# A change to a kernel

A Trainium2 kernel in Tile. Each change is traced through the code before it is run; then its result is given, and at the end why.

## The inputs

From the reference program:

~~~python
D_MODEL = 1024
BATCH = 1
SEQ = 512
DEPTH = 1
CHUNK = 64
Q_BLOCK = 128
EPS = 1e-6
D_FF = 2816
N_MOD = 9
GDN_HEADS = 4
GDN_DK = 128
GDN_DV = 128
CONV_K = 4
MLA_HEADS = 4
MLA_NOPE = 128
MLA_ROPE = 64
MLA_V = 128
MLA_Q_LORA = 384
MLA_KV_LORA = 256
ROPE_BASE = 10000.0
GDN_WIDTH = GDN_HEADS * GDN_DV
MLA_WIDTH = MLA_HEADS * MLA_V
MIX_WIDTH = GDN_WIDTH + MLA_WIDTH
IN_SPLITS = (GDN_HEADS * GDN_DK,
             GDN_HEADS * GDN_DK,
             GDN_WIDTH,
             GDN_WIDTH,
             GDN_HEADS,
             GDN_HEADS,
             MLA_Q_LORA,
             MLA_KV_LORA,
             MLA_ROPE)
N_IN = sum(IN_SPLITS)
IN_OFFSETS = tuple(int(o) for o in np.cumsum(IN_SPLITS)[:-1])
kernel_name = "hybrid_gdn_mla_macaron_adaln_block"
~~~

The reference program's inputs, by name, type and shape:

~~~text
x: float32 [1, 512, 1024]
c: float32 [1, 1024]
positions: int32 [1, 512]
w_ada: float32 [1, 1024, 9216]
b_ada: float32 [1, 9216]
ffn1_w_in: float32 [1, 1024, 5632]
ffn1_w_out: float32 [1, 2816, 1024]
w_in: float32 [1, 1024, 2760]
gdn_conv_w: float32 [1, 4, 1536]
gdn_a_log: float32 [1, 4]
gdn_dt_bias: float32 [1, 4]
gdn_norm_w: float32 [1, 128]
mla_q_norm_w: float32 [1, 384]
mla_w_uq: float32 [1, 384, 768]
mla_kv_norm_w: float32 [1, 256]
mla_w_ukv: float32 [1, 256, 1024]
qkn_q_nope: float32 [1, 128]
qkn_q_rope: float32 [1, 64]
qkn_k_nope: float32 [1, 128]
qkn_k_rope: float32 [1, 64]
mla_out_norm_w: float32 [1, 128]
w_out: float32 [1, 1024, 1024]
ffn2_w_in: float32 [1, 1024, 5632]
ffn2_w_out: float32 [1, 2816, 1024]
~~~

## The kernel

This version passes the check below. Parts that the changes do not touch are left out, as marked.

~~~python
import math
from contextlib import contextmanager
import numpy as np
import concourse.bass as bass
import concourse.tile as tile
from concourse import mybir
from concourse.masks import make_identity
from concourse._compat import with_exitstack
F32 = mybir.dt.float32
F32R = mybir.dt.float32r
I32 = mybir.dt.int32
AF = mybir.ActivationFunctionType
ALU = mybir.AluOpType
AX = mybir.AxisListType
P = 128
NT = 512
D = 1024
KT = D // P
NB = NT // P
DFF = 2816
FT = DFF // P
# ... lines 22 to 27 stand in the diff
        for g in list(gens):
            if next(g, "end") == "end":
                gens.remove(g)
class Side:
    def __init__(self, wide=1):
        self.todo, self.open, self.wide, self.at = [], [], wide, 0
    def add(self, *gens):
        self.todo.extend(gens)
    def step(self, n=1):
        for _ in range(n):
            while len(self.open) < self.wide and self.todo:
                self.open.append(self.todo.pop(0))
            if not self.open:
                return
            self.at %= len(self.open)
            if next(self.open[self.at], "end") == "end":
                self.open.pop(self.at)
            else:
                self.at += 1
# ... lines 47 to 49 left out
class Rates:
    def __init__(self, sides, rates):
        self.sides, self.rates, self.at = sides, rates, 0
    def step(self, n=1):
        self.at += n
        for side, r in zip(self.sides, self.rates):
            side.step(int(self.at * r + .01) - int((self.at - n) * r + .01))
class Block:
    def __init__(self, ctx, tc, ins, out):
        self.ctx, self.tc, self.nc, self.ins, self.out = ctx, tc, tc.nc, ins, out
        self.cp = ctx.enter_context(tc.tile_pool(name="cp", bufs=1))
        self.sp = ctx.enter_context(tc.tile_pool(name="sp", bufs=4))
        self.wp = ctx.enter_context(tc.tile_pool(name="wp", bufs=4))
        self.slots = ctx.enter_context(tc.tile_pool(name="slots", bufs=56))
        self.late = None
        self.psa = ctx.enter_context(tc.tile_pool(name="psa", bufs=3, space=bass.MemoryType.PSUM))
        self.psb = ctx.enter_context(tc.tile_pool(name="psb", bufs=5, space=bass.MemoryType.PSUM))
        self.n = 0
        self.mod = {}
        self.specs, self.ready = [], []
        self.tabled = None
    def name(self, s):
        self.n += 1
        return f"{s}{self.n}"
    def slot(self, dt=F32, s="s", late=False):
        pool = self.slots if not (late and self.late) else self.late
        return pool.tile([P, NT], dt, tag="slot", name=self.name(s))
    def const(self, shape, dt=F32, s="c"):
        n = self.name(s)
        return self.cp.tile(shape, dt, tag=n, name=n)
    def small(self, w, s="m", bufs=4):
        return self.sp.tile([P, w], F32, tag=f"{s}{w}", name=self.name(s), bufs=bufs)
    def acc(self):
        return self.psa.tile([P, NT], F32, tag="a", name=self.name("pa"))
    def aux(self):
        return self.psb.tile([P, NT], F32, tag="b", name=self.name("pb"))
    def load(self, dst, src):
        return self.nc.sync.dma_start(dst, src)
    @contextmanager
    def traced(self):
        every = self.nc.cur_bb.bb.instructions
        last, found = every[-1], []
        yield found
        found += every[next(k for k in reversed(range(len(every))) if every[k] is last) + 1:]
    def follow(self, ins, name):
        self.tc.add_manual_dep(ins, name, mybir.DependencyInfo(
            mybir.DependencyClass.NoSync, mybir.DependencyReason.DATA), reason="issue order")
    @contextmanager
    def in_order(self):
        with self.traced() as block:
            yield
        self.ends = {}
        for i in block:
            if i.engine in self.ends:
                self.follow(i, self.ends[i.engine])
            self.ends[i.engine] = i.name
    @contextmanager
    def matmuls_in_order(self, after=None):
# ... lines 108 to 117 left out
    def behind(self):
        ends = self.ends
        with self.traced() as block:
            yield
        for i in block:
            if i.engine in ends:
                self.follow(i, ends[i.engine])
    def table(self, *args, **kw):
        ins = self.nc.scalar.activation(*args, **kw).ins
        if self.tabled:
            self.follow(ins, self.tabled)
        self.tabled = ins.name
    def rsqrt(self, v, n, y=None, t=None):
        nc = self.nc
        y = self.small(n, "ry", bufs=6) if y is None else y
# ... lines 133 to 140 left out
        for _ in range(3):
# ... lines 142 to 145 left out
    def split_w(self, raw, hi, lo):
        self.nc.scalar.copy(hi, raw)
        self.nc.vector.tensor_tensor(out=lo, in0=raw, in1=hi.bitcast(F32), op=ALU.subtract)
    def w_tiles(self):
        t = lambda dt, tag: self.wp.tile([P, 8, P], dt, tag=tag, name=self.name(tag))
        return t(F32, "wr"), t(F32R, "wh"), t(F32R, "wl")
    def unit(self, src, kts=8):
        raw, hi, lo = self.w_tiles()
        self.load(raw[:, :kts, :], src.rearrange("(k p) f -> p k f", p=P))
        self.split_w(raw[:, :kts, :], hi[:, :kts, :], lo[:, :kts, :])
        return hi, lo
    def unit_wide(self, src):
        raw, hi, lo = self.w_tiles()
        self.load(raw.rearrange("p (k e) f -> p k (e f)", k=4), src.rearrange("(k p) f -> p k f", p=P))
        self.split_w(raw, hi, lo)
        half = lambda w, e: w.rearrange("p (k e) f -> p k e f", k=4)[:, :, e, :]
        return [(half(hi, e), half(lo, e)) for e in range(2)]
    def unit_krab(self):
        w = self.ins["w_in"][0]
        raw, hi, lo = self.w_tiles()
        self.nc.gpsimd.memset(raw[:, :, 72:], 0.0)
        self.load(raw[:, :, 0:64], w[:, 2696:2760].rearrange("(k p) f -> p k f", p=P))
        self.load(raw[:, :, 64:72], w[:, 2048:2056].rearrange("(k p) f -> p k f", p=P))
        self.split_w(raw, hi, lo)
        return hi, lo
# ... lines 171 to 184 stand in the diff
        self.specs.append(self.unit_krab)
        for c0 in (512, 0, 1024, 1536):
            for h in range(4):
                cols(w, c0 + h * P)
# ... lines 189 to 195 stand in the diff
    def next_unit(self, ahead=1):
        self.prefetch(1 + ahead)
        return self.ready.pop(0)
    def mm3(self, out, wh, wl, xh, xl, start, stop):
        mm = self.nc.tensor.matmul
        mm(out, wh, xh, start=start, stop=False)
        mm(out, wh, xl, start=False, stop=False)
        mm(out, wl, xh, start=False, stop=stop)
    def dense(self, p, unit, xs, ts=slice(0, NT), k0=0, k1=KT, last=KT - 1, off=0):
        hi, lo = unit
        for k in range(k0, k1):
            xh, xl = xs[k + off]
            self.mm3(p[:, ts], hi[:, k, :], lo[:, k, :], xh[:, ts], xl[:, ts], k + off == 0, k + off == last)
    def setup(self):
        nc, ins = self.nc, self.ins
        self.vecs = self.slot(s="vecs")[:, :P]
        self.load(self.vecs[72:80, :], ins["c"].rearrange("o (t p) -> (o t) p", p=P))
        self.load(self.vecs[0:72, :], ins["b_ada"].rearrange("o (t p) -> (o t) p", p=P))
        xd = ins["x"][0]
        self.xtok = [[self.slot(s="xt") for _ in range(2)] for _ in range(NB)]
        for b in range(NB):
            for j in range(2):
                self.load(self.xtok[b][j], xd[b * P:(b + 1) * P, j * NT:(j + 1) * NT])
        self.ident = self.const([P, P], s="ident")
        make_identity(nc, self.ident)
        self.ones = self.const([P, P], s="ones")
        nc.gpsimd.memset(self.ones, 1.0)
        self.mhalf = self.const([P, 16], s="mhalf")
        nc.gpsimd.memset(self.mhalf, -0.5)
        nc.scalar.activation(self.small(1, "warm"), self.ones[:, 0:1], AF.Silu)
    def phase0(self):
        nc = self.nc
        xall = self.const([P, KT, NT], s="xT")
        self.xT = [xall[:, t, :] for t in range(KT)]
        ss = self.const([P, 2 * NB], s="ss")
# ... lines 231 to 233 left out
        self.sc = self.const([P, 8], s="sc")
        nc.scalar.activation(self.sc, pv[:, 72:80], AF.Silu)
        self.vT = self.const([P, 72], s="vT")
        nc.vector.tensor_copy(self.vT, pv[:, :72])
        self.sel4 = self.const([P, 1], s="sel4")
# ... lines 239 to 244 left out
        tiles = [(b, j) for b in range(NB) for j in range(2)]
# ... lines 246 to 263 left out
        def weights(kt):
            raw, hi, lo = loads[kt][1]
# ... lines 266 to 282 left out
        hh, hl = self.h[0]
        nc.scalar.activation(hh, t, AF.Identity, scale=self.c2[:, 0:1], bias=self.c1[:, 0:1])
# ... lines 285 to 289 left out
        for kt in range(KT):
            (hi, lo), (xh, xl) = w, self.h[kt]
            more = kt + 1 < KT
            if kt + 2 < KT:
                loads.append(self.phase0_load(kt + 2))
            if kt == 0:
                for j in range(6):
                    nc.tensor.matmul(pu[j], hi[:, j, :], xh, start=True, stop=False)
                rb = self.spread_diag(dg, NB)
            for j in range(6):
# ... lines 300 to 303 left out
                if j == 2 and more:
                    columns(kt + 1, *cols)
                    self.modulate([kt + 1], slice(0, NT), rb, self.c2, self.c1)
                    if kt == 0:
                        w = weights(kt + 1)
                if kt > 0:
                    self.mm3(pu[j], hi[:, j, :], lo[:, j, :], xh, xl, False, kt == KT - 1)
                else:
                    nc.tensor.matmul(pu[j], hi[:, j, :], xl, start=False, stop=False)
                    nc.tensor.matmul(pu[j], lo[:, j, :], xh, start=False, stop=False)
        return pu
    def phase0_load(self, kt):
        a1, win = self.ins["w_ada"][0], self.ins["ffn1_w_in"][0]
        a = self.p0.tile([P, KT, 2, P], F32, tag="ar", name=self.name("ar"))
        w = self.w_tiles()
        def ada():
            for m in range(2):
                self.load(a[:, :, m, :], a1[:, m * D + kt * P:m * D + (kt + 1) * P].rearrange("(k p) n -> p k n", p=P))
        ada()
        self.loaded = self.load(w[0][:, :6, :].rearrange("p (m j) f -> p m (j f)", m=2),
                  win[kt * P:(kt + 1) * P, :].rearrange("p (m f) -> p m f", m=2)[:, :, :384])
        return a, w
    def phase0_cols(self, kt, a):
        nc = self.nc
        pg = self.aux()
        for q in range(4):
            for e in range(2):
                kc = 2 * q + e
                nc.tensor.matmul(pg[32 * q:32 * q + 32, :256], self.sc[:, kc:kc + 1].to_broadcast([P, 32]),
                                 a[:, kc], start=(e == 0), stop=(e == 1), tile_position=(0, 32 * q))
        sg = self.slot(s="sg")[:, :256]
        nc.scalar.copy(sg, pg[:, :256])
# ... lines 336 to 341 stand in the diff
        nc = self.nc
        n = r.shape[1]
        dg = self.slot(s="dg")
        for i in range(n):
            nc.vector.tensor_scalar(out=dg[:, i * P:(i + 1) * P], in0=self.ident, scalar1=r[:, i:i + 1], scalar2=None,
                                    op0=ALU.mult)
        return dg
    def spread_diag(self, dg, n):
# ... lines 350 to 352 left out
        rb = self.slot(s="rb")
        nc.scalar.copy(rb[:, :n * P], pr[:, :n * P])
        return rb
    def modulate(self, kts, ts, rb, scale, shift):
        nc = self.nc
        w = ts.stop - ts.start
        def low(kt, t):
            hh, hl = self.h[kt]
            nc.vector.scalar_tensor_tensor(out=hl[:, ts], in0=t[:, :w], scalar=shift[:, kt:kt + 1],
                                           in1=hh[:, ts].bitcast(F32), op0=ALU.add, op1=ALU.subtract)
        last = None
        for kt in kts:
            t = self.slot(s="hm")
            nc.vector.scalar_tensor_tensor(out=t[:, :w], in0=self.xT[kt][:, ts], scalar=scale[:, kt:kt + 1], in1=rb[:, :w],
                                           op0=ALU.mult, op1=ALU.mult)
            nc.scalar.activation(self.h[kt][0][:, ts], t[:, :w], AF.Identity, bias=shift[:, kt:kt + 1])
            if last:
                low(*last)
            last = (kt, t)
        low(*last)
    def square_in(self, t, ts, acc):
        nc = self.nc
        w = ts.stop - ts.start
        if t == 0:
            nc.scalar.activation(acc[:, ts], self.xT[t][:, ts], AF.Square)
            return
        sq = self.slot(s="sq")
# ... lines 380 to 394 stand in the diff
        with self.matmuls_in_order(self.last_mm):
# ... lines 396 to 402 stand in the diff
                    drain(nb)
                    self.prefetch(1)
        return ps
    def colsum(self, sq):
        nc = self.nc
        n = sq.shape[1] // P
        pc = self.aux()
# ... lines 410 to 417 left out
    def ada_rest(self, groups, late=False):
        nc = self.nc
        a1 = self.ins["w_ada"][0]
        waiting = None
        def pair(kc, o):
            src = a1[kc * P:(kc + 2) * P, o:o + NT]
            if late:
                a = [self.slot(s="ar") for _ in range(2)]
                for e in range(2):
                    self.load(a[e], src[e * P:(e + 1) * P])
                return a
            a = self.early.tile([P, 2, NT], F32, tag="ar", name=self.name("ar"), bufs=3)
            self.load(a, src.rearrange("(k p) n -> p k n", p=P))
            return [a[:, e] for e in range(2)]
        for g in groups:
            accs = []
            for c in range(4 * g, min(4 * g + 4, 14)):
                acc = self.slot(s="aa") if late else self.early.tile([P, NT], F32, tag="aa", name=self.name("aa"), bufs=6)
                for kc in range(0, KT, 2):
                    for e, a in enumerate(pair(kc, 2 * D + c * NT)):
                        sc = self.sc[:, kc + e:kc + e + 1]
                        if kc + e == 0:
                            nc.vector.tensor_scalar(out=acc, in0=a, scalar1=sc, scalar2=None, op0=ALU.mult)
                        else:
                            nc.vector.scalar_tensor_tensor(out=acc, in0=a, scalar=sc, in1=acc, op0=ALU.mult, op1=ALU.add)
                    yield
                    if waiting and kc in (2, 4):
                        if next(waiting, "end") == "end":
                            waiting = None
                accs.append(acc)
            waiting = self.ada_columns(g, accs)
        yield
        yield
        for _ in waiting:
            yield
            yield
    def ada_columns(self, g, accs):
# ... lines 455 to 467 left out
        src = pt.rearrange("p (s q) -> p s q", s=4)[:, :, 0:32 * n:32]
        bias = self.vT[:, 16 + 16 * g:16 + 16 * g + 4 * n].rearrange("p (q s) -> p s q", s=4)
        nc.vector.tensor_tensor(out=col.rearrange("p (q s) -> p s q", s=4), in0=src, in1=bias, op=ALU.add)
        for h in range(n // 2):
            j = 2 + 2 * g + h
            part = col[:, 8 * h:8 * h + 8]
# ... lines 474 to 478 left out
    def glu(self, pg, pu, late=False):
        nc = self.nc
        s = self.slot(s="sg")
        nc.scalar.activation(s, pg, AF.Silu)
        a = self.slot(s="af")
        nc.vector.tensor_tensor(out=a, in0=s, in1=pu, op=ALU.mult)
        ah, al = self.slot(F32R, "ah", late), self.slot(F32R, "al", late)
        nc.scalar.copy(ah, a)
        nc.vector.tensor_tensor(out=al, in0=a, in1=ah.bitcast(F32), op=ALU.subtract)
        return ah, al
    def proj(self, p=None):
        u = self.next_unit()
        p = p or self.acc()
        self.dense(p, u, self.h)
        return p
    def late_enter(self, n):
        self.late_pool = self.tc.tile_pool(name="late", bufs=n)
        self.late = self.late_pool.__enter__()
    def late_exit(self):
        self.late_pool.__exit__(None, None, None)
        self.late = None
    def ffn1(self):
        with self.tc.tile_pool(name="p0", bufs=3) as self.p0:
            with self.in_order():
                pu = self.phase0()
        self.late_pool = self.tc.tile_pool(name="early", bufs=4)
        self.early = self.late_pool.__enter__()
        with self.behind():
            act = [self.glu(pu[f], pu[3 + f]) for f in range(3)]
        side, consts = Side(), Side()
        side.add(self.ada_rest((0, 1)))
        consts.add(self.mixer_consts())
        def units(f0, f1):
            for f in range(f0, f1):
                ps = []
                for _ in range(2):
                    u, p = self.next_unit(), self.acc()
                    for k in (0, 4):
                        self.dense(p, u, self.h, k0=k, k1=k + 4)
                    side.step()
                    ps.append(p)
                side.step(1)
                consts.step()
                act.append(self.glu(*ps, f >= 17))
        with self.behind():
            units(3, 6)
        units(6, 17)
        side.flush()
        self.late_exit()
# ... lines 528 to 542 stand in the diff
                u = units[i] if units else self.next_unit()
                if fine:
                    self.dense(p, u, act, ts, 0, 4, FT - 1, k0)
                    yield
# ... lines 547 to 575 stand in the diff
            drain(parts(last + 1, ha, units))
            self.new_h()
            na = self.norm_half(0, accum, norm)
            for i, _ in enumerate(parts(last + 1, hb, units, True)):
                if i in (1, 3, 4):
                    next(na, None)
                if i % 2:
                    self.prefetch(i // 2 + 1)
            for i, _ in enumerate(parts(last, hb)):
                drain(na)
                self.prefetch(3)
        return self.norm_half(1, accum, norm)
    def store(self, t, blocks):
        nc = self.nc
        b0, n = blocks[0], len(blocks)
        p = self.aux()
        for i, b in enumerate(blocks):
            nc.tensor.transpose(p[:, i * P:(i + 1) * P], self.xT[t][:, b * P:(b + 1) * P], self.ident)
        o = self.slot(s="o")
        nc.scalar.copy(o[:, :n * P], p[:, :n * P])
# ... lines 596 to 609 stand in the diff
        nc, ins = self.nc, self.ins
        cw = self.slot(s="cw")[:57, :P]
        pos_i = self.slot(I32, s="posi")[:NB, :P]
        vb = self.const([P, 136], s="vb")
        with self.tc.issue_after(self.loaded.ins):
            self.load(cw[:48, :], ins["gdn_conv_w"][0].rearrange("j (t p) -> (j t) p", p=P))
            self.load(pos_i, ins["positions"].rearrange("o (b p) -> (o b) p", p=P))
            row = 48
            self.vcol = {}
            for name, n in (("mla_q_norm_w", 3), ("mla_kv_norm_w", 2), ("gdn_norm_w", 1), ("qkn_q_nope", 1),
                            ("qkn_k_nope", 1), ("mla_out_norm_w", 1)):
                self.load(cw[row:row + n, :], ins[name].rearrange("o (t p) -> (o t) p", p=P))
# ... lines 622 to 624 left out
            for name, n in (("gdn_a_log", 4), ("gdn_dt_bias", 4), ("qkn_q_rope", 64), ("qkn_k_rope", 64)):
                self.load(vb[:, o:o + n], ins[name][0].partition_broadcast(P))
# ... lines 627 to 631 left out
        self.cwT = self.const([P, 57], s="cwT")
# ... lines 633 to 638 left out
        pos = self.const([P, NB], s="pos")
# ... lines 640 to 652 left out
        for nm, gain, sc in (("q", self.gqr, 192.0 ** -0.5), ("k", self.gkr, 1.0)):
            both = self.slot(s="rope").rearrange("p (e b c) -> p e b c", e=2, b=NB)
            c, s = both[:, 0], both[:, 1]
            for j in range(2):
                gj = gain[:, 32 * j:32 * j + 32].unsqueeze(1).to_broadcast([P, NB, 32])
                go = gain[:, 32 - 32 * j:64 - 32 * j].unsqueeze(1).to_broadcast([P, NB, 32])
# ... lines 659 to 708 left out
        for _ in range(2):
# ... lines 710 to 741 left out
    def split(self, src, nm):
        nc = self.nc
        hi, lo = self.slot(F32R, nm + "h"), self.slot(F32R, nm + "l")
# ... lines 745 to 747 left out
    def mul(self, out, a, b, eng=None):
        (eng or self.nc.vector).tensor_tensor(out=out, in0=a, in1=b, op=ALU.mult)
# ... lines 750 to 756 left out
    def latents(self, nb):
# ... lines 758 to 762 left out
        ps = self.first_units(3, nb, 1, (6, 15, 14))
        def gather(ps):
            parts, acc = [], None
            for p in ps:
# ... lines 767 to 769 left out
                if acc is None:
                    acc = sq
# ... lines 772 to 775 left out
        qp, acc = gather(ps)
        ps = [pk]
# ... lines 778 to 780 left out
        kp, acc = gather(ps)
# ... lines 782 to 787 left out
    def lifts(self, lq, wq, lkv, wkv, s):
# ... lines 789 to 799 left out
        drain(gates)
    def up_weight(self, name, gain, kts, width):
# ... lines 802 to 809 left out
        for g in range(2):
            parts = []
            for kt in range(kts):
                hi, lo = self.slot(F32R, "uh"), self.slot(F32R, "ul")
# ... lines 814 to 823 left out
        ts = slice(b * P, (b + 1) * P)
        for kt, (wh, wl) in enumerate(ws):
# ... lines 826 to 828 left out
    def up(self, lat, ws, width):
        parts, r = lat
        out = [[None, None] for _ in range(NB)]
        for g in range(2):
            for b in range(NB):
                p = self.up_mm(parts, ws[g], width, b)
                t = self.slot(s="upo")
                self.nc.scalar.activation(t[:, :width], p[:, :width], AF.Copy, scale=r[:, b:b + 1])
                out[b][g] = t
                yield
        return out
    def up_kv(self, lat, ws, gen):
        nc = self.nc
        parts, r = lat
# ... lines 843 to 854 left out
    def gates(self):
# ... lines 856 to 858 left out
        t4 = lambda x: x.rearrange("p (b h) -> p b h", b=NB)
# ... lines 860 to 885 left out
        pg = self.aux()
# ... lines 887 to 893 left out
        self.eG, self.eD, self.gl = sm("eG"), sm("eD"), sm("gl")
# ... lines 895 to 928 left out
        nc.scalar.activation(a, p, AF.Copy, scale=wj(3))
# ... lines 930 to 955 left out
        self.kt = []
# ... lines 957 to 970 left out
    def by_pairs(self, dst, h, ed, kh, x):
        nc = self.nc
        pa = self.aux()
        for p in range(NB):
            ps = slice(p * P, (p + 1) * P)
            nc.tensor.matmul(pa[:, ps], kh[:, ps], x[:, ps], start=True, stop=True)
        for p in range(NB):
            ps = slice(p * P, (p + 1) * P)
# ... lines 979 to 982 left out
        self.at = [self.slot(s="at") for _ in range(NB)]
# ... lines 984 to 1032 left out
    def inverse(self, p):
# ... lines 1034 to 1036 left out
        at = self.at[p]
# ... lines 1038 to 1046 left out
        py = self.aux()
# ... lines 1048 to 1059 left out
        py, y = self.aux(), self.slot(s="Y")
# ... lines 1061 to 1083 left out
        py, y = self.aux(), self.slot(s="Y")
# ... lines 1085 to 1105 left out
        kt = self.kt[p]
# ... lines 1107 to 1127 left out
    def recur(self, p):
# ... lines 1129 to 1131 left out
        S, last = self.S, p == NB - 1
        ts = slice(p * P, (p + 1) * P)
# ... lines 1134 to 1178 left out
        on = self.head_scale(self.o[p], r)
# ... lines 1180 to 1185 left out
        ts = slice(p * P, (p + 1) * P)
# ... lines 1187 to 1199 left out
        on = self.slot(s="on")
# ... lines 1201 to 1208 left out
        self.nc.scalar.activation(t, pt, AF.Copy, scale=gain)
        return t
    def prep_q(self, q):
        nc = self.nc
        room = self.slot(s="sq3")
        s3, ve = room[:, :48], room[:, 48:80]
# ... lines 1215 to 1223 left out
        s3 = s3.rearrange("p (q e) -> p q e", e=3)
# ... lines 1225 to 1307 left out
    def attend(self, i, g, v):
        nc = self.nc
        n = (i + 1) * P
        ts = slice(i * P, (i + 1) * P)
        heads = (2 * g, 2 * g + 1)
        ps = [self.aux() for _ in heads]
# ... lines 1314 to 1330 left out
        both = 2 * n <= NT
        pT = []
        for e in range(2):
            if e == 0 or not both:
                pt = self.aux()
            at = e * n if both else 0
# ... lines 1337 to 1364 left out
        on = self.head_scale(self.ao[h], r)
# ... lines 1366 to 1372 left out
        nc.scalar.activation(mh, pt, AF.Copy, scale=gain)
        nc.vector.scalar_tensor_tensor(out=ml, in0=pt, scalar=gain, in1=mh.bitcast(F32), op0=ALU.mult, op1=ALU.subtract)
    def mixer(self, nb):
# ... lines 1376 to 1381 left out
        self.ao, self.al, self.left, self.mixed = [None] * 4, [None] * 4, [NB] * 2, [None] * 8
# ... lines 1383 to 1434 left out
        accum = self.slot(s="na")
# ... lines 1436 to 1443 left out
        while self.wk[1] is None or deltas.open or deltas.todo:
            chain.step(2)
            deltas.step()
            rest.step(4)
            if not rest.open and not rest.todo:
                fill.step(1)
        def loosely(side, n):
# ... lines 1451 to 1457 stand in the diff
            for p in range(NB):
                while self.wk[p] is None:
                    loosely(chain, 1)
                for _ in self.recur(p):
                    loosely(chain, 2)
                    loosely(rest, 4)
                    if not rest.open and not rest.todo:
# ... lines 1465 to 1468 left out
                if p == 1:
                    def half():
                        while len(gated.todo) + len(gated.open) > 2:
                            yield
                        yield from self.out_half(0, accum)
                    fill.add(half())
            while rest.open or rest.todo:
                loosely(rest, 1)
# ... lines 1477 to 1486 stand in the diff
            if t % 2 == 0:
                u = self.next_unit(ahead=1)
            p = self.acc()
            for k in range(4):
                self.dense(p, u[t % 2], self.mixed[4:], k0=k, k1=k + 1, last=3)
                if k < 3:
                    yield
            nc.vector.scalar_tensor_tensor(out=self.xT[t], in0=p, scalar=self.mod[5][:, t:t + 1], in1=self.xT[t],
                                           op0=ALU.mult, op1=ALU.add)
            yield
    def out_half(self, half, accum, na=None):
        nc = self.nc
        ts = slice(half * HALF, half * HALF + HALF)
        if half == 0:
            self.wide = []
        for t in range(KT):
            if half == 0 and t % 2 == 0:
                self.wide.append(self.next_unit(ahead=1 if t < 6 else 0))
            if half == 1 and t > 0 and t % 2 == 0:
                self.prefetch(t // 2)
            p = self.acc()
            self.dense(p, self.wide[t // 2][t % 2], self.mixed, ts, k1=4, last=3)
            yield
            nc.vector.scalar_tensor_tensor(out=self.xT[t][:, ts], in0=p[:, ts], scalar=self.mod[5][:, t:t + 1],
                                           in1=self.xT[t][:, ts], op0=ALU.mult, op1=ALU.add)
            self.square_in(t, ts, accum)
            if na and t in (1, 2, 5):
                next(na, None)
@with_exitstack
def tile_block(ctx, tc, ins, out):
    k = Block(ctx, tc, ins, out)
    k.plan_units()
    k.setup()
# ... lines 1520 to 1527 stand in the diff
def kernel(**inputs):
    import numpy as _np
    import concourse.bacc as _bacc
    from concourse.bass_utils import run_bass_kernel_spmd as _run
    nc = _bacc.Bacc("TRN2", target_bir_lowering=False, num_devices=1)
    arrays, ins = {}, {}
    for name in _INS:
        a = _np.ascontiguousarray(inputs[name])
        arrays[f"in_{name}"] = a
        ins[name] = nc.dram_tensor(f"in_{name}", a.shape, mybir.dt.from_np(a.dtype), kind="ExternalInput").ap()
    out = nc.dram_tensor("out_x", (1, NT, D), F32, kind="ExternalOutput").ap()
    with tile.TileContext(nc) as tc:
        tile_block(tc, ins, out)
    r = _run(nc, [arrays], core_ids=[0])
    return r.results[0]["out_x"]
~~~

## The check

Each version is built for the chip and then run in the instruction-level simulator with its race detector on. The run must end, and the outputs must be finite and agree with the reference within bounds. A version can fail by a data race, a semaphore race, a deadlock, NaN or inf, wrong values, a read of memory that it has not written, or a refusal by the build. The simulator fills memory that was never written with NaN and refuses most reads of bytes that still belong to an earlier tile. Tile gives a tile its slot at its first write; tiles of one tag take their slots in the order in which the code first writes them, while other ready work may be reordered; a deadlock over slots is found when the kernel is built.

## Change 1, to the kernel above

~~~diff
--- before.py
+++ after.py
@@ -22,6 +22,8 @@
 EPS = 1e-6
 HALF = NT // 2
 KPARTS = ((0, 8), (8, 8), (16, 6))
+PLAIN = 3
+STEPS = {0: "up0", 1: "up1", 3: "s2", 4: "s3", 6: "s1", 9: "s4", 12: "gate1"}
 def drain(*gens):
     gens = list(gens)
     while gens:
@@ -171,14 +173,15 @@
     def plan_units(self):
         ins = self.ins
         cols = lambda w, c: self.specs.append(lambda: self.unit(w[:, c:c + P]))
-        def ffn(w1, w2, first, ts):
-            for f in range(first, FT):
+        def up(w1, f0, f1):
+            for f in range(f0, f1):
                 cols(w1, f * P)
                 cols(w1, DFF + f * P)
-            for t in ts:
-                for k0, n in KPARTS:
-                    self.specs.append(lambda k0=k0, n=n, t=t: self.unit(w2[k0 * P:(k0 + n) * P, t * P:(t + 1) * P], n))
-        ffn(ins["ffn1_w_in"][0], ins["ffn1_w_out"][0], 3, [*range(KT), KT - 2])
+        up(ins["ffn1_w_in"][0], 3, FT)
+        w2 = ins["ffn1_w_out"][0]
+        for t in (*range(KT), KT - 2):
+            for k0, n in KPARTS:
+                self.specs.append(lambda k0=k0, n=n, t=t: self.unit(w2[k0 * P:(k0 + n) * P, t * P:(t + 1) * P], n))
         w = ins["w_in"][0]
         for c in (2056, 2184, 2312, 2440, 2568):
             cols(w, c)
@@ -189,7 +192,7 @@
         for r in (4, 0):
             for t in range(0, KT, 2):
                 self.specs.append(lambda r=r, t=t: self.unit_wide(ins["w_out"][0][r * P:(r + 4) * P, t * P:(t + 2) * P]))
-        ffn(ins["ffn2_w_in"][0], ins["ffn2_w_out"][0], 0, range(KT))
+        up(ins["ffn2_w_in"][0], 0, PLAIN)
     def prefetch(self, n):
         while len(self.ready) < n and self.specs:
             self.ready.append(self.specs.pop(0)())
@@ -336,6 +339,32 @@
         return sg, pg
     def new_h(self):
         self.h = [(self.slot(F32R, "hh"), self.slot(F32R, "hl")) for _ in range(KT)]
+    def new_forms(self):
+        self.tm = [self.slot(s="tm") for _ in range(KT)]
+        self.B = [[self.slot(F32R, "hb") for _ in range(2)] for _ in range(KT)]
+    def modulate_forms(self, kts, ts, rb, scale, shift):
+        nc = self.nc
+        for kt in kts:
+            t, b = self.tm[kt][:, ts], self.B[kt][ts.start // HALF]
+            nc.vector.scalar_tensor_tensor(out=t, in0=self.xT[kt][:, ts], scalar=scale[:, kt:kt + 1], in1=rb[:, :HALF],
+                                           op0=ALU.mult, op1=ALU.mult)
+            nc.scalar.activation(b[:, :HALF], t, AF.Identity, bias=shift[:, kt:kt + 1])
+        for kt in kts:
+            t, b = self.tm[kt][:, ts], self.B[kt][ts.start // HALF]
+            nc.vector.scalar_tensor_tensor(out=b[:, HALF:], in0=t, scalar=shift[:, kt:kt + 1],
+                                           in1=b[:, :HALF].bitcast(F32), op0=ALU.add, op1=ALU.subtract)
+    def mm_both(self, out, w, b, start, stop):
+        hi, lo = w
+        mm = self.nc.tensor.matmul
+        kw = dict(skip_group_check=True)
+        mm(out, hi, b[:, :HALF], start=start, stop=False, **kw)
+        mm(out, hi, b[:, HALF:], start=False, stop=False, **kw)
+        mm(out, lo, b[:, :HALF], start=False, stop=stop, **kw)
+    def dense_half(self, p, unit, half, k0, k1):
+        hi, lo = unit
+        ts = slice(half * HALF, half * HALF + HALF)
+        for k in range(k0, k1):
+            self.mm_both(p[:, ts], (hi[:, k, :], lo[:, k, :]), self.B[k][half], k == 0, k == KT - 1)
     def rstd_diag(self, v):
         return self.diag(self.rms_cols(v, v.shape[1], D))
     def diag(self, r):
@@ -380,15 +409,15 @@
         nc.scalar.activation(sq[:, :w], self.xT[t][:, ts], AF.Square)
         eng = nc.gpsimd if w < NT and ts.start == 0 else nc.vector
         eng.tensor_tensor(out=acc[:, ts], in0=acc[:, ts], in1=sq[:, :w], op=ALU.add)
-    def norm_half(self, half, acc, j):
+    def norm_half(self, half, acc, j, forms=False):
         ts = slice(half * HALF, half * HALF + HALF)
         dg = self.rstd_diag(self.colsum(acc[:, ts]))
         yield
         rb = self.spread_diag(dg, HALF // P)
         for k in range(0, KT, 2):
-            self.modulate(range(k, k + 2), ts, rb, self.mod[j + 1], self.mod[j])
-            yield
-    def first_units(self, n, nb, lead, marks):
+            (self.modulate_forms if forms else self.modulate)(range(k, k + 2), ts, rb, self.mod[j + 1], self.mod[j])
+            yield
+    def first_units(self, n, nb, lead, marks, forms=False):
         units = [self.next_unit(ahead=0) for _ in range(n)]
         ps = [self.acc() for _ in range(n)]
         first = [(kt, i) for kt in range(KT) for i in range(lead)] + [(kt, i) for i in range(lead, n) for kt in range(KT)]
@@ -396,7 +425,10 @@
             for half in range(2):
                 ts = slice(half * HALF, half * HALF + HALF)
                 for at, (kt, i) in enumerate([(kt, i) for kt in range(KT) for i in range(n)] if half else first):
-                    self.dense(ps[i], units[i], self.h, ts, kt, kt + 1)
+                    if forms:
+                        self.dense_half(ps[i], units[i], half, kt, kt + 1)
+                    else:
+                        self.dense(ps[i], units[i], self.h, ts, kt, kt + 1)
                     if half == 0 and at in marks:
                         next(nb, None)
                 if half == 0:
@@ -528,15 +560,14 @@
         self.late_enter(12)
         units(17, FT)
         return act
-    def down(self, act, gate, norm=None):
-        nc = self.nc
-        accum = self.slot(s="na") if norm else None
+    def down(self, act, gate, norm):
+        nc = self.nc
+        accum = self.slot(s="na")
         full, ha, hb = slice(0, NT), slice(0, HALF), slice(HALF, NT)
         def finish(t, ts, p):
             nc.vector.scalar_tensor_tensor(out=self.xT[t][:, ts], in0=p[:, ts], scalar=gate[:, t:t + 1],
                                            in1=self.xT[t][:, ts], op0=ALU.mult, op1=ALU.add)
-            if norm:
-                self.square_in(t, ts, accum)
+            self.square_in(t, ts, accum)
         def parts(t, ts, units=None, fine=False):
             p = self.acc()
             for i, (k0, n) in enumerate(KPARTS):
@@ -547,29 +578,15 @@
                 self.dense(p, u, act, ts, 4 if fine else 0, n, FT - 1, k0)
                 yield
             finish(t, ts, p)
-        last = KT - 2 if norm else KT - 1
+        last = KT - 2
         side = Side()
-        if norm:
-            side.add(self.ada_rest((2, 3), True))
+        side.add(self.ada_rest((2, 3), True))
         for t in range(last):
-            if norm and t == 1:
+            if t == 1:
                 self.masks()
             for i, _ in enumerate(parts(t, full)):
                 side.step((2, 1, 2)[i])
-                if not norm and i == 1 and t > 0:
-                    self.store(t - 1, range(NB))
         side.flush()
-        if not norm:
-            t = KT - 1
-            units = [self.next_unit(ahead=0) for _ in KPARTS]
-            for i, _ in enumerate(parts(t, ha, units)):
-                if i == 1:
-                    self.store(t - 1, range(NB))
-            for i, _ in enumerate(parts(t, hb, units)):
-                if i == 1:
-                    self.store(t, range(2))
-            self.store(t, range(2, 4))
-            return None
         drain(parts(last, ha))
         units = [self.next_unit(ahead=0) for _ in KPARTS]
         with self.matmuls_in_order():
@@ -596,14 +613,220 @@
         self.load(self.out[0][b0 * P:(b0 + n) * P, t * P:(t + 1) * P].rearrange("(b p) n -> p b n", p=P),
                   o[:, :n * P].rearrange("p (b n) -> p b n", b=n))
     def ffn2(self, nb):
-        act = []
-        ps = self.first_units(3, nb, 2, (7, 18, 15))
-        act.append(self.glu(ps[0], ps[1]))
-        act.append(self.glu(ps[2], self.proj(self.aux())))
-        for f in range(2, FT):
-            pg = self.proj()
-            act.append(self.glu(pg, self.proj(), f >= 17))
-        self.down(act, self.mod[8])
+        with self.tc.tile_pool(name="ws", bufs=1) as self.ws:
+            ps = self.first_units(PLAIN, nb, 2, (7, 18, 15), True)
+            with self.in_order():
+                self.ffn2_rest(ps)
+    def glu_forms(self, k, which):
+        nc, v = self.nc, self.nc.vector
+        a, b = self.tm[k], self.tm[k + 4]
+        lo, hi = slice(0, HALF), slice(HALF, NT)
+        shift = self.mod[6][:, k + 4:k + 5]
+        if which == 0:
+            self.tv[k] = t = self.slot(s="tv")
+            nc.gpsimd.tensor_tensor(out=t[:, lo], in0=a[:, lo], in1=a[:, hi], op=ALU.subtract)
+            v.scalar_tensor_tensor(out=t[:, hi], in0=b[:, hi], scalar=shift, in1=t[:, lo], op0=ALU.add, op1=ALU.add)
+            names = ("t1", "t2")
+        else:
+            old, t = self.tv[k], self.slot(s="tv")
+            v.scalar_tensor_tensor(out=t[:, lo], in0=b[:, hi], scalar=self.dsh[:, k:k + 1], in1=a[:, hi], op0=ALU.add,
+                                   op1=ALU.subtract)
+            v.scalar_tensor_tensor(out=t[:, hi], in0=b[:, lo], scalar=shift, in1=old[:, hi], op0=ALU.add,
+                                   op1=ALU.subtract, reverse1=True)
+            names = ("t3", "t4")
+        for name, part, eng in zip(names, (lo, hi), (nc.gpsimd, nc.vector) if which == 0 else (nc.vector, nc.gpsimd)):
+            f = self.slot(F32R, "hf")
+            self.T[name].append(f)
+            nc.scalar.copy(f[:, lo], t[:, part])
+            eng.tensor_tensor(out=f[:, hi], in0=t[:, part], in1=f[:, lo].bitcast(F32), op=ALU.subtract)
+    def pair_tasks(self, f, base, add):
+        nc, v, w = self.nc, self.nc.vector, self.ins["ffn2_w_in"][0]
+        r = {}
+        flat = lambda t: t.rearrange("p k f -> p (k f)")
+        A, B = slice(0, NT), slice(NT, 2 * NT)
+        def tiles(names, pool, tags, dt):
+            for n, tag in zip(names, tags):
+                r[n] = pool.tile([P, 2 * NT], dt, tag=tag, name=self.name(tag))
+        def load():
+            for n, c in (("g", f * P), ("u", DFF + f * P)):
+                t = self.wp.tile([P, 8, P], F32, tag="wr", name=self.name("wr"))
+                self.load(t, w[:, c:c + P].rearrange("(k p) f -> p k f", p=P))
+                r[n] = flat(t)
+        def sums():
+            tiles(("x", "y"), self.ws, ("sx", "sy"), F32)
+            v.tensor_tensor(out=r["y"][:, A], in0=r["g"][:, A], in1=r["g"][:, B], op=ALU.add)
+            nc.gpsimd.tensor_tensor(out=r["x"][:, A], in0=r["u"][:, A], in1=r["g"][:, A], op=ALU.add)
+        def sums2():
+            v.scalar_tensor_tensor(out=r["x"][:, B], in0=r["y"][:, A], scalar=-1.0, in1=r["u"][:, A], op0=ALU.mult,
+                                   op1=ALU.subtract)
+            nc.gpsimd.tensor_tensor(out=r["y"][:, B], in0=r["u"][:, B], in1=r["x"][:, B], op=ALU.subtract)
+        def hi(name, src, part=slice(0, 2 * NT)):
+            def go():
+                if name == "g1":
+                    r["g1h"], r["g1l"] = self.slot(F32R, "gh"), self.slot(F32R, "gl")
+                elif name == "y":
+                    tiles(("yh", "yl"), self.ws, ("yh", "yl"), F32R)
+                else:
+                    for e in "hl":
+                        r[name + e] = flat(self.wp.tile([P, 8, P], F32R, tag="w" + e, name=self.name("w" + e)))
+                nc.scalar.copy(r[name + "h"], r[src][:, part])
+            return go
+        def lo(name, src, part=slice(0, 2 * NT)):
+            def go():
+                v.tensor_tensor(out=r[name + "l"], in0=r[src][:, part], in1=r[name + "h"].bitcast(F32), op=ALU.subtract)
+            return go
+        def early_copy(name, part):
+            def go():
+                if name not in r:
+                    r[name] = self.slot(s=name)
+                nc.scalar.copy(r[name][:, part], r["A"][:, :HALF])
+            return go
+        L, H = slice(0, HALF), slice(HALF, NT)
+        def both():
+            r["cc"] = self.slot(s="cc")
+            v.tensor_tensor(out=r["cc"], in0=r["xp"], in1=r["BC"], op=ALU.add)
+        def gate0():
+            v.tensor_tensor(out=r["uc"][:, H], in0=r["uc"][:, L], in1=r["BC"][:, H], op=ALU.add)
+            nc.scalar.activation(r["uc"][:, H], r["uc"][:, H], AF.Silu, scale=-1.0)
+        def gate1():
+            nc.scalar.activation(r["cc"][:, H], r["cc"][:, H], AF.Silu, scale=-1.0)
+        def act1():
+            v.tensor_tensor(out=r["cc"][:, H], in0=r["cc"][:, H], in1=r["A"][:, :HALF], op=ALU.mult)
+        def act0():
+            v.tensor_tensor(out=r["cc"][:, L], in0=r["cc"][:, L], in1=r["uc"][:, H], op=ALU.mult)
+            r["ah"] = self.slot(F32R, "ah")
+            nc.scalar.copy(r["ah"], r["cc"])
+        def act_low():
+            al = self.slot(F32R, "al")
+            v.tensor_tensor(out=al, in0=r["cc"], in1=r["ah"].bitcast(F32), op=ALU.subtract)
+            self.act.append((r["ah"], al))
+        for at, go in ((-13, load), (-8, sums), (-5, sums2), (-6, hi("u", "u")), (-4, lo("u", "u")), (-4, hi("x", "x")),
+                       (-3, lo("x", "x")), (-3, hi("y", "y")), (-2, lo("y", "y")), (-1, hi("g1", "g", B)),
+                       (0, lo("g1", "g", B)), (1, early_copy("xp", L)), (4, early_copy("uc", L)), (7, early_copy("xp", H)),
+                       (8, both), (9, gate1), (11, act1), (13, gate0), (15, act0), (16, act_low)):
+            add(base + at, go)
+        return r
+    def product(self, r, what):
+        if "A" not in r:
+            r["A"], r["BC"] = self.aux(), self.aux()
+        L, H = slice(0, HALF), slice(HALF, NT)
+        b = lambda k0, e: [self.B[k][e] for k in range(k0, k0 + 4)]
+        out, w, part, xs, start, stop = {
+            "up0": (r["A"][:, L], "u", 0, b(0, 0), True, False), "up1": (r["BC"][:, L], "u", 1, b(4, 0), True, True),
+            "s2": (r["A"][:, L], "x", 1, self.T["t2"], False, False), "s3": (r["BC"][:, H], "x", 0, self.T["t3"], True, False),
+            "s1": (r["A"][:, L], "y", 0, self.T["t1"], False, False), "s4": (r["A"][:, L], "y", 1, b(4, 1), False, True),
+            "gate1": (r["BC"][:, H], "g1", 0, self.T["t4"], False, True)}[what]
+        for k in range(4):
+            c = slice(part * NT + k * P, part * NT + k * P + P)
+            self.mm_both(out, (r[w + "h"][:, c], r[w + "l"][:, c]), xs[k], start and k == 0, stop and k == 3)
+    def ffn2_rest(self, ps):
+        nc = self.nc
+        self.act, self.tv = [], [None] * 4
+        self.T = {n: [] for n in ("t1", "t2", "t3", "t4")}
+        sh = self.mod[6]
+        self.dsh = self.const([P, 4], s="dsh")
+        nc.vector.tensor_tensor(out=self.dsh, in0=sh[:, 4:8], in1=sh[:, 0:4], op=ALU.subtract)
+        tasks = {}
+        add = lambda at, go: tasks.setdefault(at, []).append(go)
+        n = FT - PLAIN
+        pairs = [self.pair_tasks(PLAIN + j, 7 * j, add) for j in range(n)]
+        def tick(to):
+            for at in sorted(t for t in tasks if t <= to):
+                for go in tasks.pop(at):
+                    go()
+        tick(-13)
+        forms = [lambda k=k, e=e: self.glu_forms(k, e) for e in range(2) for k in range(4)]
+        self.act.append(self.glu(ps[0], ps[1]))
+        prev, at = ps[2], -12
+        for i in range(3, 2 * PLAIN):
+            p, u = self.acc(), self.next_unit(ahead=1 if i + 1 < 2 * PLAIN else 0)
+            for half in range(2):
+                for k in (0, 4):
+                    self.dense_half(p, u, half, k, k + 4)
+                    if forms:
+                        forms.pop(0)()
+                    tick(at)
+                    at += 1
+            if i % 2:
+                self.act.append(self.glu(prev, p))
+            prev = p
+        w2 = self.ins["ffn2_w_out"][0]
+        gate = self.mod[8]
+        def unit(t, k0, m):
+            return self.unit(w2[k0 * P:(k0 + m) * P, t * P:(t + 1) * P], m)
+        def finish(t, ts, p):
+            nc.vector.scalar_tensor_tensor(out=self.xT[t][:, ts], in0=p[:, ts], scalar=gate[:, t:t + 1],
+                                           in1=self.xT[t][:, ts], op0=ALU.mult, op1=ALU.add)
+        def down(k0, m, held):
+            full = slice(0, NT)
+            units = [unit(t, k0, m) for t in range(2)]
+            yield
+            acts = self.act[k0:k0 + m]
+            for t in range(KT):
+                if t + 2 < KT:
+                    units.append(unit(t + 2, k0, m))
+                if t == KT - 2:
+                    for go in held:
+                        go()
+                p = self.acc()
+                self.dense(p, units[t], acts, full, 0, m, m - 1)
+                finish(t, full, p)
+        ends = {KPARTS[c][0] + KPARTS[c][1] - 1 - PLAIN: KPARTS[c] for c in range(2)}
+        stop = 7 * (n - 1)
+        waiting = None
+        for s in range(0, stop + 13):
+            i = (s - 12) // 7
+            if (s - 12) % 7 == 0 and i in ends:
+                at = 7 * (i + 4) - 13
+                held = [go for go in tasks.get(at, []) if go.__name__ == "load"]
+                tasks[at] = [go for go in tasks.get(at, []) if go not in held]
+                waiting = down(*ends[i], held)
+                next(waiting)
+            tick(s)
+            if waiting and (s - 17) % 7 == 0:
+                drain(waiting)
+                waiting = None
+            for j in range(n):
+                if s - 7 * j in STEPS:
+                    self.product(pairs[j], STEPS[s - 7 * j])
+            if s == stop + 3:
+                k0, m = KPARTS[2]
+                units = [unit(t, k0, m) for t in range(2)]
+                accs = [self.acc() for _ in range(3)]
+                open_ = lambda t, a, b: self.dense(accs[t], units[t], self.act[k0:], slice(0, NT), a, b, m - 1)
+            if s == stop + 7:
+                open_(0, 0, 4)
+                units.append(unit(2, k0, m))
+            if s == stop + 10:
+                open_(1, 0, 2)
+        tick(stop + 13)
+        open_(1, 2, 4)
+        open_(2, 0, 4)
+        tick(stop + 16)
+        units.append(unit(3, k0, m))
+        full = slice(0, NT)
+        for t in range(KT):
+            if t < 3:
+                p = accs[t]
+                open_(t, 4, 6)
+            elif t < KT - 1:
+                p = self.acc()
+                self.dense(p, units[t], self.act[k0:], full, 0, m, m - 1)
+            if 4 <= t + 2 < KT and t >= 2:
+                units.append(unit(t + 2, k0, m))
+            if t < KT - 1:
+                finish(t, full, p)
+            if t > 0:
+                self.store(t - 1, range(NB))
+        t = KT - 1
+        p = self.acc()
+        for half in range(2):
+            ts = slice(half * HALF, half * HALF + HALF)
+            self.dense(p, units[t], self.act[k0:], ts, 0, m, m - 1)
+            finish(t, ts, p)
+            if half:
+                self.store(t, range(2))
+        self.store(t, range(2, 4))
     def bc(self, col, n, w=P):
         return col.unsqueeze(2).to_broadcast([col.shape[0], n, w])
     def mixer_consts(self):
@@ -1451,7 +1674,7 @@
             with self.traced() as block:
                 side.step(n)
             self.loose.update(i.name for i in block)
-        na = self.norm_half(0, accum, 6)
+        na = self.norm_half(0, accum, 6, True)
         self.mixed[:4] = [(self.slot(F32R, "mh"), self.slot(F32R, "ml")) for _ in range(4)]
         with self.matmuls_in_order():
             gated = Side(wide=NB)
@@ -1477,10 +1700,10 @@
             fill.step(4)
             gated.flush()
             fill.flush()
-            self.new_h()
+            self.new_forms()
             drain(self.out_half(1, accum, na))
             drain(na)
-        return self.norm_half(1, accum, 6)
+        return self.norm_half(1, accum, 6, True)
     def out_attended(self):
         nc = self.nc
         for t in range(KT):
@@ -1520,8 +1743,8 @@
     act = k.ffn1()
     nb = k.down(act, k.mod[2], 3)
     nb = k.mixer(nb)
+    k.late_exit()
     k.ffn2(nb)
-    k.late_exit()
 _INS = ['x', 'c', 'positions', 'w_ada', 'b_ada', 'ffn1_w_in', 'ffn1_w_out', 'w_in', 'gdn_conv_w', 'gdn_a_log',
         'gdn_dt_bias', 'gdn_norm_w', 'mla_q_norm_w', 'mla_w_uq', 'mla_kv_norm_w', 'mla_w_ukv', 'qkn_q_nope',
         'qkn_q_rope', 'qkn_k_nope', 'qkn_k_rope', 'mla_out_norm_w', 'w_out', 'ffn2_w_in', 'ffn2_w_out']
~~~

### Trace

1. Hunks in order.
 - `PLAIN`, `STEPS`: constants for a schedule of seven products per gate/up pair.
 - `plan_units`: ffn2 keeps only 6 specs (3 gate, 3 up); ffn2's down specs go.
 - `new_forms`, `modulate_forms`, `mm_both`, `dense_half`: 8 `tm` slots and 16 `hb` slots, with hi in columns 0..255 and lo in 256..511.
 - `norm_half`, `first_units`: a `forms` switch.
 - `down`: the branches without a norm are removed.
 - `ffn2`, `glu_forms`, `pair_tasks`, `product`, `ffn2_rest`: pool `ws` (bufs=1; tags `sx`, `sy`, `yh`, `yl`), tags `wr/wh/wl` (bufs 4), `psa` 3 banks, `psb` 5 banks, all inside `in_order`.
 - `mixer`, `tile_block`: forms for norm 6; `late_exit` moves ahead of ffn2.

2. Are the six remaining specs consumed correctly? `first_units(PLAIN, ...)` takes three (g0, u0, g1). The loop `range(3, 2 * PLAIN)` takes u1, g2, u2. `glu(ps[0], ps[1])`, then `glu(prev, p)` at i = 3 and i = 5, give acts 0..2. A bank is released in time because `glu(ps[0], ps[1])` precedes the next `self.acc()`.

3. Is the seven-product arithmetic right? Let G = -g.
 - `y[A]` = g0+g1 = -(G0+G1); `x[A]` = u0+g0 = u0-G0; `x[B]` = -(g0+g1)-u0; `y[B]` = u1-x[B].
 - `t1` = B11-B12 (shift cancels); `t2` = B22+t1; `t3` = B22-B12 (through `dsh`); `t4` = t2-B21 by `reverse1=True`.
 - A[L] takes up0, s2, s1, s4. `xp[L]` is read after up0, `uc[L]` after s2, `xp[H]` after s1.
 - `cc` = xp+BC gives up·tokens0 in L and -gate·tokens1 in H. `uc[H]` after gate1 gives -gate·tokens0. `scale=-1.0` undoes the sign.
 The values agree, given the order.

4. Does a `start` destroy a partial sum? In BC, up1 is complete (`True, True`) before s3 opens columns H with start. The Trainium skill says such a matmul clears written-bits over the bank, not data, and nothing further accumulates into L. gate1 continues H without start. This closes. `gpsimd` in the new code has only SBUF operands (`t`, `a`, `f`, `r["x"]`, `r["y"]`, `r["u"]`, `r["g"]`), so its ban on PSUM is kept.

5. PSUM slots for pairs: pair j holds A until `act1` (base+11) and BC until `gate0` (base+13). Pair j+2 first writes at base+14, so at most four of five banks are held. No suspicion remains.

6. `wr`: pair j's `u` ends at base-4 and its `g` at base+0 (`lo("g1", "g", B)`). Pair j+2 loads at base+1, by which time two slots are free. For `wh`, pair 0's u ends at s=1 and its x at s=4. Pair 1's u is written at 1 and its x at 3, so with bufs 4 there is room.

7. `wh` during the first `down`: i=4 at s=40 gives two units, and pair 6 holds u and x.
 - Pair 7's `hi u` at tick 43 waits for pair 6's up1 at s=43.
 - Its `hi x` at tick 45 waits for `dense` of t=0.
 - Unit 2 waits for t=1, and unit 3 for t=2.
 - Each of those PE steps needs only earlier scalar and vector work; `finish(0)` stands before unit 3's subtract, freeing the bank that t=3 needs.
 It stalls but moves on.

8. `ws`, tags `sx` and `sy`, one slot each: pair 0 writes at tick -8 and -5, and last reads at -3 (`lo x`) and -2 (`lo y`). Pair 1 writes at 7-8 = -1. This closes by emission order.

9. `ws`, tags `yh` and `yl`, one slot each: `tiles(("yh", "yl"), self.ws, ("yh", "yl"), F32R)`. Who reads pair 0's `yh` last? `hi("y", "y")` writes it at tick -3. `STEPS` has 6: "s1" and 9: "s4", both with w = "y". The last reader is therefore s4 at s=9. Pair 1 (base 7) runs `hi("y", "y")` at 7-3 = 4, five steps earlier. The slot is still held, so pair 1's scalar copy must wait for pair 0's s4.

10. Is that only a stall? The scalar stream must be followed.
 - Tick 4: pair 0's `early_copy("uc", L)`, then pair 1's `nc.scalar.copy(r["yh"], r["y"])`.
 - Tick 7: pair 0's `early_copy("xp", H)`, that is `nc.scalar.copy(r[name][:, part], r["A"][:, :HALF])`.
 - s=9: pair 0's s4 writes the same `r["A"][:, L]` with start False, so it must wait until the tick 7 copy has read it.

 `in_order` adds for every instruction `self.follow(i, self.ends[i.engine])`, an edge to the previous instruction of the same engine, and `ffn2_rest` lies wholly inside it. Thus the tick 7 copy cannot go ahead of the tick 4 copy.

11. The cycle: pair 1's `yh` copy waits for the slot, which waits for pair 0's s4; s4 waits for pair 0's `xp` H copy; that copy waits, by scalar order, for pair 1's `yh` copy. Could another slot open it? Pool `ws` has `bufs=1`, and the `tile` call inside `tiles` passes no `bufs`. Could the scheduler move the copy later? The `in_order` edges forbid it. It closes on the first pair and would recur for any middle pair: pair 8 has s4 at 65, while pair 9's `yh` copy is at 60.

12. Pair 1's `lo y` at tick 5 would meet the same held `yl` slot, on the vector engine. `both` at tick 8 and `finish` come behind it, so vector would be stuck as well.

13. Space for `ws`: four tags of 1024 fp32 make 16 KiB per partition, opened after `late` (12 slots of 2 KiB, 24 KiB) is closed. Growth is not positive, and no refusal for space shows.

14. The remaining tail: units t=0..2 with `accs`, then `open_` parts (0..4, 4..6) and stores. The parts of accs[0] cover 0..4 then 4..6, and of accs[1] 0..2, 2..4, 4..6, with stop at m-1. Nothing wrong appears there.

15. Weighing: arithmetic, PSUM flags, `wr/wh/wl` and banks all hold. The single-slot `yh` forms a wait cycle that every schedule allowed by `in_order` contains, so the forecast is a deadlock over slots found while the kernel is being built.

Verdict before the run: it deadlocks (chance of passing: 4 in 100).

### Result

The version deadlocked.

~~~text
DeadlockException: Deadlock detected!
Tile yh1416_7052 (needed by I-7054, InstTensorCopy from kernel.py::672) is waiting for a slot of tag 'yh' of pool 'ws' (bufs=1); all of that tag's slots are held by yh1396_6952.
Tile wr1429_7112 (needed by I-7113, InstDMACopy from kernel.py::89) is waiting for a slot of tag 'wr' of pool 'wp' (bufs=4); all of that tag's slots are held by wr1388_6895, wr1411_7015, wr1412_7017, wr1428_7110.
If the tiles on a line above must be live at the same time, raise bufs= for their tag or give some of them another tag.
  line 1762, in kernel: with tile.TileContext(nc) as tc:
~~~

## Trying a fix

Steps 9 to 11 found this fault: yh1396_6952 is pair 0's tile and yh1416_7052 pair 1's, in the one slot of tag 'yh'. The wr1429_7112 line follows from the stall. Tags `yh` and `yl` need two slots each; `sx` and `sy` do not.

~~~diff
--- before.py
+++ after.py
@@ -645,7 +645,7 @@
         flat = lambda t: t.rearrange("p k f -> p (k f)")
         A, B = slice(0, NT), slice(NT, 2 * NT)
-        def tiles(names, pool, tags, dt):
+        def tiles(names, pool, tags, dt, bufs=1):
             for n, tag in zip(names, tags):
-                r[n] = pool.tile([P, 2 * NT], dt, tag=tag, name=self.name(tag))
+                r[n] = pool.tile([P, 2 * NT], dt, tag=tag, name=self.name(tag), bufs=bufs)
         def load():
             for n, c in (("g", f * P), ("u", DFF + f * P)):
@@ -666,5 +666,5 @@
                     r["g1h"], r["g1l"] = self.slot(F32R, "gh"), self.slot(F32R, "gl")
                 elif name == "y":
-                    tiles(("yh", "yl"), self.ws, ("yh", "yl"), F32R)
+                    tiles(("yh", "yl"), self.ws, ("yh", "yl"), F32R, 2)
                 else:
                     for e in "hl":
~~~

With two slots, pair j+2 first writes `yh` at base+11 and `yl` at base+12, both after pair j's s4 at base+9, so no wait points backward. `ws` grows from 16 to 24 KiB per partition, exactly what the closed `late` pool held; the small `dsh` constant is extra. Slot waits around the two `down` passes and the numerical bounds remain as risks, but the counts recomputed for `wh`, `slots` and the PSUM banks leave room. Chance of passing: 85 in 100.

The patched version passed the check.

The run confirms that two slots each for `yh` and `yl` remove the wait cycle, that the `wr` wait went with it, and that 24 KiB for `ws` builds. The outputs agree with the reference in the simulator; the patched version was not run on a chip. The patch cures the fault for the check, adds no ordering and gives up only 8 KiB per partition. `yl` was mended alongside; no run tested either tag alone.

## Why change 1 failed

The rule comes from the code and the message: a slot is held until its tile's last reader, and `in_order` fixes each engine's order. A one-slot tag therefore fails once its last reader waits for something queued behind the next tile's first write. Before the change nothing could close this cycle: pool `ws` did not exist, and the ffn2 weights were split into tags `wh` and `wl` of pool `wp` with `bufs=4`.

On a chip. The build stops while the instructions are being ordered, so no program exists and nothing reaches a chip.

The trace in hindsight. The forecast of a deadlock was right, and deciding steps 9 to 11 hold. Step 1's "all inside `in_order`" is too wide: `ffn2` calls `first_units` before that block, while `ffn2_rest` lies wholly inside it, as step 10 says. Step 6's count for `wr` holds; the `wr` wait is a consequence of the stuck copy that the trace did not list. Step 12 named `yl`, which the patched version also gives two slots. The patched version's build bears out step 7 about `wh`, and it shows that even 24 KiB for `ws`, more than the 16 KiB of step 13, fits.

To carry over. When a software pipeline with fixed per-engine order gives a tag one slot, compare the tick of the next item's first write with the tick of the current item's last reader, and see whether that reader waits for something queued behind the write.
